# A change to a kernel

A Trainium2 kernel in raw Bass. Each change is traced through the code before it is run; then its result is given, and at the end why.

## The inputs

From the reference program:

~~~python
D_MODEL = 1024
BATCH = 1
SEQ = 256
DEPTH = 2
CHUNK = 64
GDN_HEADS = 4
GDN_DK = 128
GDN_DV = 128
CONV_K = 4
GDN_QK = GDN_HEADS * GDN_DK
GDN_V = GDN_HEADS * GDN_DV
CONV_CH = 2 * GDN_QK + GDN_V
SWA_Q_HEADS = 8
SWA_KV_HEADS = 2
SWA_HEAD_DIM = 64
SWA_Q = SWA_Q_HEADS * SWA_HEAD_DIM
SWA_KV = SWA_KV_HEADS * SWA_HEAD_DIM
WINDOW = 128
WINDOW_CHUNKS = WINDOW // CHUNK
ROT_DIM = SWA_HEAD_DIM // 4
ROPE_THETA = 500000.0
D_FF = 3584
N_EXPERTS = 8
TOP_K = 2
EPS = 1e-6
IN_SPLITS = (GDN_QK, GDN_QK, GDN_V, GDN_V, GDN_HEADS, GDN_HEADS,
             SWA_Q, SWA_KV, SWA_KV, D_MODEL, D_MODEL)
IN_WIDTH = sum(IN_SPLITS)
kernel_name = "hybrid_gdn_swa_moe_block"
~~~

The reference program's inputs, by name, type and shape:

~~~text
x: float32 [1, 256, 1024]
c: float32 [1, 1024]
positions: int32 [1, 256]
ada_w: float32 [2, 1024, 6144]
ada_b: float32 [2, 6144]
norm_mix_w: float32 [2, 1024]
norm_ffn_w: float32 [2, 1024]
w_in: float32 [2, 1024, 4872]
conv_w: float32 [2, 4, 1536]
a_log: float32 [2, 4]
dt_bias: float32 [2, 4]
gdn_norm_w: float32 [2, 128]
sinks: float32 [2, 8]
w_a_out: float32 [2, 512, 1024]
w_b_out: float32 [2, 512, 1024]
w_mix_out: float32 [2, 1024, 1024]
ffn_w_gate: float32 [1, 1024, 3584]
ffn_w_up: float32 [1, 1024, 3584]
ffn_w_down: float32 [1, 3584, 1024]
router_w: float32 [1, 1024, 8]
router_b: float32 [1, 8]
moe_w_gate: float32 [1, 8, 1024, 3584]
moe_w_up: float32 [1, 8, 1024, 3584]
moe_w_down: float32 [1, 8, 3584, 1024]
final_norm_w: float32 [1024]
~~~

## The kernel

This version passes the check below. Parts that the changes do not touch are left out, as marked.

~~~python
import math
from contextlib import ExitStack
import numpy as np
import concourse.bass as bass
from concourse import mybir
F32 = mybir.dt.float32
F32R = mybir.dt.float32r
BF16 = mybir.dt.bfloat16
I32 = mybir.dt.int32
ALU = mybir.AluOpType
ACT = mybir.ActivationFunctionType
AX = mybir.AxisListType
P = 128
EPS = 1e-6
NEG = -1e30
CHUNK = 64
ROPE_THETA = 500000.0
def build_program(nc, x, c, positions, ada_w, ada_b, norm_mix_w, norm_ffn_w, w_in, conv_w, a_log,
                  dt_bias, gdn_norm_w, sinks, w_a_out, w_b_out, w_mix_out, ffn_w_gate, ffn_w_up,
                  ffn_w_down, router_w, router_b, moe_w_gate, moe_w_up, moe_w_down, final_norm_w, out):
    D = x.shape[2]
    T = x.shape[1]
    L = ada_w.shape[0]
    KO = D // P
    TB = T // P
    LEVELS = 7
    KEYS1 = 3 * CHUNK
    H = a_log.shape[1]
    DK = P
    NQH = sinks.shape[1]
    DH = CHUNK
    G = 2
    J = NQH // G
    F = ffn_w_gate.shape[2]
    E = moe_w_gate.shape[1]
    FC = F // 512
    ROT = DH // 4
    HALF = ROT // 2
    C_SWA = 4 * H * DK + 2 * H
    C_GATE = C_SWA + NQH * DH + 2 * G * DH
    C_BA = 4 * H * DK
    CTAPS = conv_w.shape[1]
    assert (D, T, L, H, NQH, E) == (1024, 256, 2, 4, 8, 8) and F % 512 == 0
    PAD = CTAPS - 1
    RAWW = T + PAD
    RING = 6
    UW = 2048
    units = []
    NQ, NQA, FED = 12, 4, 1
    for q in range(NQA):
        for kh in range(2):
            units.append((("ada", 0, q, kh), False))
    units.append((("qkvz", 0, 0), True))
    ada0 = [("ada", 0, q, kh) for q in range(NQA, NQ) for kh in range(2)]
    def ada_units(n):
        for _ in range(n):
            units.append((ada0.pop(0), False))
    def mixer_units(l):
        for j in range(0 if l else 1, 6):
            units.append((("qkvz", l, j), True))
# ... lines 61 to 67 stand in the diff
        for j in (6, 7):
            units.append((("qkvz", l, j), True))
# ... lines 70 to 76 stand in the diff
            units.append((("wa", l, cc), True))
# ... lines 78 to 84 stand in the diff
    ada_many = [0] + [3 if i in (3, 6, 9, 11) else 2 for i in range(1, 2 * FC - 1)] + [0]
    ada_upto = [sum(ada_many[:i + 1]) // 2 for i in range(2 * FC)]
    assert sum(ada_many) == len(ada1) and ada_upto[-1] == NQ + 2
    for i in range(2 * FC):
        units.append((("fg", i), True))
        for n in range(ada_many[i]):
            if n == 1:
                units.append((("fu", i), True))
            units.append((ada1.pop(0), False))
        if ada_many[i] < 2:
            units.append((("fu", i), True))
        if i > 0:
            units.append((("fd", i - 1), True))
    units.append((("fd", 2 * FC - 1), True))
    mixer_units(1)
    u_of = {k: n for n, (k, _) in enumerate(units)}
    split_keys = [k for k, pe_ in units if pe_]
    s_of = {k: n for n, k in enumerate(split_keys)}
    U0, S0 = len(units), len(split_keys)
    MU = 6 * FC
    NS_MIX, NS_FFN, NS_MOE = 2, 3, 3
    buf_of, free_at, last_in, n_ffn = [], [], {}, 0
    for s, k in enumerate(split_keys):
        if k[0] in ("fg", "fu", "fd"):
            if n_ffn == 0:
                last_in[2] = split_keys.index(("wa", 0, 1))
            b, n_ffn = (2 - n_ffn) % NS_FFN, n_ffn + 1
        elif k == ("qkvz", 1, 0):
            b = 2
        elif k == ("mix", L - 1, 1, 1):
            b, last_in[2] = 2, split_keys.index(("wa", L - 1, 1))
        else:
            b = s % NS_MIX
        buf_of.append(b)
        free_at.append(last_in[b] + 1 if b in last_in else None)
        last_in[b] = s
    assert not ada1 and U0 % RING == 0 and MU % RING == 0 and S0 % NS_MOE == 0 and MU % NS_MOE == 0
    MOE_BUF = (1, 0, 2)
    moe_units = []
    for fc in range(FC):
        moe_units += [("g", fc, 0), ("g", fc, 1), ("u", fc, 0), ("u", fc, 1)]
        if fc > 0:
            moe_units += [("d", fc - 1, 0), ("d", fc - 1, 1)]
    moe_units += [("d", FC - 1, 0), ("d", FC - 1, 1)]
    mp = {k: n for n, k in enumerate(moe_units)}
    assert len(moe_units) == MU
    turned_after = {(mp[("d", f - 1, 0)] if f else mp[("g", 1, 0)]): f for f in range(FC)}
    def k_rows(ap):
        return ap.rearrange("(k p) n -> p k n", p=P)
    def unit_dram(key):
        kind, l = key[0], key[1]
        if kind == "ada":
            q, kh = key[2:]
            return k_rows(ada_w[l, kh * 512:(kh + 1) * 512, q * 512:(q + 1) * 512]), 4
        if kind == "qkvz":
            return k_rows(w_in[l, :, key[2] * 256:(key[2] + 1) * 256]), 8
        if kind == "swq":
            return k_rows(w_in[l, key[2] * 512:(key[2] + 1) * 512, C_SWA:C_SWA + 512]), 4
        if kind == "swkv":
            return k_rows(w_in[l, :, C_SWA + 512:C_SWA + 768]), 8
        if kind == "gate":
            return k_rows(w_in[l, :, C_GATE + key[2] * 256:C_GATE + (key[2] + 1) * 256]), 8
        if kind == "wa":
            return k_rows(w_a_out[l, :, key[2] * 512:(key[2] + 1) * 512]), 4
        if kind == "mix":
            cc, kh = key[2:]
            return k_rows(w_mix_out[l, kh * 512:(kh + 1) * 512, cc * 512:(cc + 1) * 512]), 4
        if kind in ("fg", "fu"):
            w = ffn_w_gate if kind == "fg" else ffn_w_up
            return k_rows(w[0, :, l * 256:(l + 1) * 256]), 8
        assert kind == "fd"
        return k_rows(ffn_w_down[0, l * 256:(l + 1) * 256, :]), 2
    ctx = ExitStack()
    with ctx:
        def sb(name, shape, dt=F32, where=ctx):
            return where.enter_context(nc.sbuf_tensor(name, shape, dt))
        def sem(name):
            return ctx.enter_context(nc.semaphore(name))
        ps = [ctx.enter_context(nc.psum_tensor(f"bank{b}", [P, 512], F32)) for b in range(8)]
        h_rows = nc.dram_tensor("h_rows", (T, D), F32, kind="Internal").ap()
# ... lines 165 to 464 left out
        COL_NM, COL_NF, COL_CONV = 0, L * KO, 2 * L * KO
# ... lines 466 to 476 left out
        def await_block(eng, m, b):
# ... lines 478 to 485 left out
            else:
                l, (cc, t) = m // 2, divmod(b, 4)
                if t == 3:
                    eng.wait_ge(split_used, s_of[("mix", l, cc, 1)] + 1)
                else:
                    eng.wait_ge(blk_ps, 13 * l + 3 * cc + t + 1)
# ... lines 492 to 578 left out
        def _(pool):
# ... lines 580 to 604 left out
            for lev in range(LEVELS + 1):
                w = 1 << (lev % LEVELS)
                link(pool.memset(lev_f[:], 0.0))
                v = lev_f[:].rearrange("p (b n) -> p b n", n=2 * w)
                lo_half = v[:, :, 0:w] if lev < LEVELS else v[:, :, w:2 * w]
                link(pool.memset(lo_half, 1.0))
                nb = P // (2 * w)
                first = w if lev < LEVELS else 0
                keep(lo_half, [[-2 * w, nb], [0, w]], -first, 1)
                keep(lo_half, [[2 * w, nb], [0, w]], first + w - 1, -1)
                link(pool.tensor_copy(lev_mask[:, lev, :], lev_f[:]))
# ... lines 616 to 675 left out
        def _(act):
# ... lines 677 to 694 left out
            def ahead(key, by=1):
                upto = min(s_of[key] + by, S0 - 1)
                while done[0] <= upto:
                    s = done[0]
                    u = u_of[split_keys[s]]
# ... lines 700 to 750 left out
            for l in range(L):
# ... lines 752 to 895 left out
                for cc in range(2):
                    ahead(("mix", l, cc, 0), 0)
                    act.wait_ge(y_sum_s, 2 * l + cc + 1)
                    act.copy(hT_hi[:, 4 * cc:4 * cc + 4, :], y_sum[:, 4 * cc:4 * cc + 4, :]).then_inc(y_hi_s, 1)
                ahead(("mix", l, 1, 1), 1)
# ... lines 901 to 1003 left out
        def _(pe):
# ... lines 1005 to 1012 left out
            def parts(key, k):
                pe.wait_ge(taken, u_of[key] + 1)
# ... lines 1015 to 1017 left out
            def ada_piece(l, q, bank, begun=False):
                pe.wait_ge(taken, u_of[("ada", l, q, 1)] + 1)
                for c in range(4):
                    ins = pe.matmul(ps[bank][:, 4 * q + c:4 * q + c + 1],
                                    ada_acc[:, (NQ * l + q) % 2, c * P:(c + 1) * P], ones[:, 0:1],
                                    start=not begun, stop=True, skip_group_check=begun)
                ins.then_inc(ada_ps, 1)
            def fed_rows(q, kh):
                u = u_of[("ada", 0, q, kh)]
                pe.wait_ge(landed[u % RING], landed_at[u])
                w = ring[:, u % RING, :].rearrange("p (k n) -> p k n", k=4)
                for kk in range(4 - FED, 4):
                    for c in range(4):
                        ins = pe.matmul(ps[0][:, 4 * q + c:4 * q + c + 1], w[:, kk, c * P:(c + 1) * P],
                                        c_silu[:, 4 * kh + kk:4 * kh + kk + 1],
                                        start=q == 0 and kh == 0 and kk == 4 - FED and c == 0, stop=False,
# ... lines 1034 to 1102 left out
            for l in range(L):
                if l == 0:
                    pe.wait_ge(csil, 1)
                    for q in range(NQA):
                        for kh in range(2 if q < NQA - 1 else 0):
                            fed_rows(q, kh)
# ... lines 1109 to 1119 left out
                        ada_piece(0, q, 0, True)
# ... lines 1121 to 1141 left out
                for kh in range(2):
                    wh, wl = parts(("swq", l, kh), 4)
                    for tb in range(TB):
                        for kk in range(4):
                            ko = 4 * kh + kk
# ... lines 1147 to 1151 left out
                pe.wait_ge(taken, u_of[("swkv", l)] + 1)
# ... lines 1153 to 1199 left out
                    for n in range(2 * (tb + 1)):
                        b = ps[ATT_BANK[T_TURN[tb] + n]]
                        if tb and n == 3:
                            pe.wait_ge(qkv_s, 8 * (l + 1))
                        for m in range(4):
                            h = 4 * (n % 2) + m
                            if tb and n < 2:
                                at = 4160 + h * KEYS1
                                ins = pe.transpose(b[:, m * P:(m + 1) * P], work[:, at - CHUNK:at + CHUNK], ident[:])
                            else:
                                ins = pe.transpose(b[:, m * P:(m + 1) * P],
                                                   a_s[tb][:, h, (CHUNK if tb else 0):(KEYS1 if tb else P)], ident[:])
                        ins.then_inc(att_ps, 1)
                def p_v(tb):
                    pe.wait_ge(att_a, NATT_A * l + 5 + 4 * tb)
                    for g in range(G):
                        b = ps[ATT_BANK[T_PV[tb] + g]]
                        for j in range(J):
                            h = g * J + j
                            o = b[:, j * P:(j + 1) * P]
                            if tb:
                                pe.matmul(o, a_v[CHUNK:P, 0, :], a_pt[CHUNK:P, h, :], start=True, stop=False)
                                ins = pe.matmul(o, a_v[:, 1, :], a_pt[:, NQH + h, :], start=False, stop=True)
                            else:
                                ins = pe.matmul(o, a_v[:, 0, :], a_pt[:, h, :], start=True, stop=True)
                        ins.then_inc(att_ps, 1)
                def spread(lhsT, rows, banks):
                    for tb in range(TB):
                        ins = pe.matmul(ps[banks + tb][:], lhsT, rows[:, tb, :], start=True, stop=True)
                    ins.then_inc(maps, 1)
                def k_products(other, banks):
                    for tb in range(TB):
                        for h in range(H):
                            ins = pe.matmul(ps[banks + tb][:, h * P:(h + 1) * P], kT[:, h, tokens(tb)],
                                            other[:, h, tokens(tb)], start=True, stop=True)
                    ins.then_inc(lat, 1)
                pe.wait_ge(grow_s, 2 * l + 1)
                spread(after_blk[:], g_rows[0], 6)
                pe.wait_ge(att_a, NATT_A * l + 3)
                scores(0)
                scores(1)
                two_blocks(("qkvz", l, 7), 3)
                turn_p(0)
                pe.wait_ge(qkn_s, 2 * l + 1)
                pe.wait_ge(pe_s, TB * (l + 1))
                k_products(kT, 6)
                p_v(0)
                turn_p(1)
                pe.wait_ge(att_a, NATT_A * l + 6)
                one_block(("gate", l, 0), 0, 0)
                p_v(1)
                pe.wait_ge(lat_s, 2 * l + 1)
                for tb in range(TB):
                    for h in range(H):
                        ins = pe.transpose(ps[6 + tb][:, h * P:(h + 1) * P], LT[:, tb * H + h, :], ident[:])
                ins.then_inc(l0_ps, 1)
                pe.wait_ge(qkn_s, 2 * l + 2)
                pe.wait_ge(att_d, NATT_D * l + 2)
                k_products(qT, 4)
                one_block(("gate", l, 0), 0, 1)
                if l == 0:
                    ada_piece(0, 4, 1)
                pe.wait_ge(inv0, l + 1)
                for lev in range(1, LEVELS):
                    for tb in range(TB):
                        if lev > 1:
                            pe.wait_ge(xx_s, 12 * l + 2 * (lev - 2) + tb + 1)
                        for h in range(H):
                            n = tb * H + h
                            ins = pe.matmul(ps[4 + tb][:, h * P:(h + 1) * P], LT[:, n, :], X[:, n, :],
                                            start=True, stop=True)
                        ins.then_inc(u_ps, 1)
                    if lev == 1:
                        spread(ones[:], g_rows[0], 2)
                        pe.wait_ge(grow_s, 2 * (l + 1))
                        spread(ones[:], g_rows[1], 6)
                    if lev > 1:
                        for tb in range(TB):
                            for h in range(H):
                                ins = pe.transpose(ps[2 + tb][:, h * P:(h + 1) * P], X[:, tb * H + h, :], ident[:])
# ... lines 1280 to 1286 stand in the diff
                        pe.wait_ge(xx_s, 12 * l + 10)
                        for n in range(4):
                            if n == 2:
                                pe.wait_ge(u_s, 12 * (l + 1))
                            src = (vT, kT)[n // 2]
                            for h in range(H):
                                ins = pe.transpose(ps[(6, 7, 4, 5)[n]][:, h * P:(h + 1) * P],
                                                   src[:, h, tokens(n % 2)], ident[:])
                            ins.then_inc(tok_ps, 1)
                    if lev == 1:
                        pe.wait_ge(exps_s, 6 * (l + 1))
                    for tb in range(TB):
                        pe.wait_ge(u_s, 12 * l + 2 * (lev - 1) + tb + 1)
                        if lev > 1:
                            pe.wait_ge(xt_s, 10 * l + 2 * (lev - 2) + tb + 1)
                        for h in range(H):
                            n = tb * H + h
                            if lev < LEVELS - 1:
                                ins = pe.matmul(ps[6 + tb][:, h * P:(h + 1) * P], XT[:, n, :], U[:, n, :],
                                                start=True, stop=True)
                            else:
                                ins = pe.matmul(ps[2 + tb][:, h * P:(h + 1) * P], U[:, n, :], XT[:, n, :],
                                                start=True, stop=True)
                        ins.then_inc(xu_ps, 1)
                pe.wait_ge(xx_s, 12 * (l + 1))
                pe.wait_ge(tok_s, 4 * (l + 1))
                def half_branch(name, cc, banks, xh, xl, half):
                    wh, wl = parts((name, l, cc), 4)
                    for t in (2 * half, 2 * half + 1):
                        for k in range(4):
                            ins = by_channel(ps[banks[half]][:, (t % 2) * T:(t % 2 + 1) * T],
                                             wh[:, k, t * P:(t + 1) * P], wl[:, k, t * P:(t + 1) * P],
                                             xh[:, k, :], xl[:, k, :], k == 0, k == 3)
                    if half == 1:
                        ins.then_inc(split_used, 1)
                def branch(*args):
                    half_branch(*args, 0)
                    half_branch(*args, 1)
                def gate_piece(i):
                    t, third = divmod(i, 3)
                    wh, wl = parts(("gate", l, 7), KO)
                    for ko in ((0, 1, 2), (3, 4, 5), (6, 7))[third]:
                        ins = by_channel(ps[3][:, t * T:(t + 1) * T], wh[:, ko, t * P:(t + 1) * P],
                                         wl[:, ko, t * P:(t + 1) * P], hT_hi[:, ko, :], hT_lo[:, ko, :],
                                         ko == 0, ko == KO - 1)
                    if i == 5:
                        ins.then_inc(split_used, 1)
                def new_values(n, src):
                    for h in range(H):
                        ins = pe.matmul(ps[5][:, h * P:(h + 1) * P], XT[:, n * H + h, :], src[:, h, :],
                                        start=True, stop=True)
                    ins.then_inc(vn_ps, 1)
                new_values(0, v_tok[:, 0])
                gate_piece(0)
                pe.wait_ge(vn_s, TB * l + 1)
                for h in range(H):
                    ins = pe.matmul(ps[6][:, h * P:(h + 1) * P], k_tok[:, 0, h, :], v_new[:, h, :],
                                    start=True, stop=True)
                ins.then_inc(su_ps, 1)
                for h in range(H):
                    ins = pe.matmul(ps[7][:, h * P:(h + 1) * P], v_new[:, h, :], AT[:, h, :], start=True, stop=True)
                ins.then_inc(o_ps, 1)
                pe.wait_ge(st_s, l + 1)
                for h in range(H):
                    ins = pe.matmul(ps[4][:, h * P:(h + 1) * P], KB[:, h, tokens(1)], state[:, h, :],
                                    start=True, stop=True)
                ins.then_inc(ks_ps, 1)
                for h in range(H):
                    pe.matmul(ps[6][:, h * P:(h + 1) * P], state[:, h, :], qT[:, h, tokens(1)],
                              start=h == 0, stop=False, skip_group_check=True)
                pe.wait_ge(res_s, l + 1)
                new_values(1, resid)
                gate_piece(1)
                pe.wait_ge(vn_s, TB * (l + 1))
                for h in range(H):
                    ins = pe.matmul(ps[6][:, h * P:(h + 1) * P], v_new[:, h, :], AT[:, H + h, :],
                                    start=False, stop=True, skip_group_check=True)
                ins.then_inc(o_ps, 1)
                gate_piece(2)
                gate_piece(3)
                pe.wait_ge(osq_s, l + 1)
                for n in range(2):
                    ins = pe.matmul(ps[4 + n][:], ones[:], o_sq[:, 2 * n:2 * n + 2, :].rearrange("p a b -> p (a b)"),
                                    start=True, stop=True)
                ins.then_inc(on_ps, 1)
                gate_piece(4)
                gate_piece(5)
                half_branch("wb", 0, (2, 3), ob_hi, ob_lo, 0)
# ... lines 1375 to 1386 stand in the diff
                pe.wait_ge(yb_s, 4 * l + 2)
                half_branch("wa", 1, (4, 5), oa_hi, oa_lo, 1)
                for kh in range(2):
                    pe.wait_ge(y_s, 2 * l + kh + 1)
                    for cc in range(2):
                        wh, wl = parts(("mix", l, cc, kh), 4)
                        for t in range(4):
                            if l == 0 and kh == 0 and cc == 1 and t == 3:
                                pe.wait_ge(yb_s, 4)
                            b = 4 * cc + t
                            for kk in range(4):
                                ko = 4 * kh + kk
                                ins = by_channel(out_block(mix_at[l], b), wh[:, kk, t * P:(t + 1) * P],
                                                 wl[:, kk, t * P:(t + 1) * P], hT_hi[:, ko, :], hT_lo[:, ko, :],
                                                 ko == 0 and mix_at[l][b][1] == 0, ko == KO - 1, True)
                            if t == 3:
                                ins.then_inc(split_used, 1)
                            elif kh == 1:
                                ins.then_inc(blk_ps, 1)
                            if l == 0 and kh == 0 and cc == 1 and t == 3:
                                ada_piece(0, 9, 1)
                            if l == L - 1 and kh == 1 and cc == 1 and t == 1:
                                for ko in range(4):
                                    logits(ko)
                if l == 0:
                    square_sums(1, 4, f_sq, (6, 0, 1, 7), lambda: None)
                    warm(7, 2)
                    def f_down(i):
                        wh, wl = parts(("fd", i), 2)
                        pe.wait_ge(fhl_s, i + 1)
                        for b in range(KO):
                            for ft in range(2):
                                ins = by_channel(out_block(ffn_at, b), wh[:, ft, b * P:(b + 1) * P],
                                                 wl[:, ft, b * P:(b + 1) * P], f_hi[i % 2][:, ft, :], f_lo[i % 2][:, ft, :],
                                                 i == 0 and ft == 0 and ffn_at[b][1] == 0,
                                                 i == 2 * FC - 1 and ft == 1, True)
                            if i == 2 * FC - 1 and b < KO - 1:
                                ins.then_inc(blk_ps, 1)
                        ins.then_inc(split_used, 1)
                    for i in range(2 * FC):
                        if i:
                            pe.wait_ge(fs_s, i)
                        if i:
                            two_blocks(("fg", i), 0)
                        else:
                            rising_blocks(("fg", 0), 0, 1)
                        if i:
                            pe.wait_ge(fh_s, i)
                        two_blocks(("fu", i), 1)
                        if i:
                            f_down(i - 1)
                        for n in range(ada_upto[i - 1] if i else 0, ada_upto[i]):
                            if n == 2:
                                pe.wait_ge(ada_s, 3)
                            ada_piece(*((0, NQ - 2 + n) if n < 2 else (1, n - 2)), 3)
                        if i == 1:
                            pe.wait_ge(upper_s, 1)
                            pe.matmul(ps[3][:, P:2 * P], ones[:], upper[:], start=True, stop=True)
                            pe.matmul(ps[3][:, 2 * P:2 * P + 2], upper[:], ones[:, 0:2], start=True,
                                      stop=True).then_inc(logit_ps, 1)
                    pe.wait_ge(fs_s, 2 * FC)
                    f_down(2 * FC - 1)
                    square_sums(2, 0, f_sq, (6, 7, 0), lambda: None)
            def turn_back(n):
                half, tb = divmod(n, TB)
                pe.wait_ge(res_b, 2 * KO + 4 * (half + 1))
                for k in range(4):
                    ins = pe.transpose(ps[(0, 2, 3, 1)[n]][:, k * P:(k + 1) * P], xT[:, 4 * half + k, tokens(tb)], ident[:])
                ins.then_inc(raw_ps, 1)
            def token_sums(ko, sq_x):
                for tb in range(TB):
                    ins = pe.matmul(ps[5][:, tb:tb + 1], sq_x[:, ko, tokens(tb)], ones[:, 0:1],
                                    start=ko == 6 and tb == 0, stop=ko == KO - 1, skip_group_check=True)
                return ins
            e_sq = e_xn[:].rearrange("p b (k t) -> p (b k) t", t=T)
            logits(4)
            logits(5)
            logits(6)
            pe.wait_ge(sqs, 14)
            token_sums(6, e_sq)
# ... lines 1467 to 1584 left out
        def _(dve):
# ... lines 1586 to 1597 left out
            def take(u):
# ... lines 1599 to 1612 left out
                l, q, kh = key[1:]
# ... lines 1614 to 1616 left out
                if kh == 0 and n >= 2:
                    dve.wait_ge(ada_ps, n - 1)
                if kh == 1:
                    dve.wait_ge(taken, u_of[("ada", l, q, 0)] + 1)
                w = ring[:, u % RING, :].rearrange("p (k n) -> p k n", k=4)
                mine = 4 - FED if n < NQA - 1 else 4
                for kk in range(mine):
                    ck = c_silu[:, 4 * kh + kk:4 * kh + kk + 1]
                    if kh == 0 and kk == 0:
# ... lines 1626 to 1632 left out
            def take_upto(u):
                while done[0] <= u:
                    take(done[0])
                    done[0] += 1
            def ahead(key, by=1):
                take_upto(u_of[split_keys[min(s_of[key] + by, S0 - 1)]])
# ... lines 1639 to 1754 left out
            take_upto(u_of[("ada", 0, 1, 0)])
# ... lines 1756 to 1759 left out
            take_upto(u_of[("ada", 0, NQA - 1, 1)])
            for l in range(L):
# ... lines 1762 to 1776 left out
                for j in range(6):
# ... lines 1778 to 1784 left out
                    for tap in range(CTAPS):
                        for t in range(2):
                            cc = COL_CONV + l * CTAPS * 12 + tap * 12 + 2 * j + t
                            src = raw[j % 2][:, t, tap:tap + T]
                            if tap == 0:
                                ins = dve.tensor_scalar(cv[j % 2][:, t, :], src, cols[:, cc:cc + 1], None, ALU.mult)
                            else:
                                dve.wait_ge(dve_c, at[t])
                                ins = dve.scalar_tensor_tensor(cv[j % 2][:, t, :], src, cols[:, cc:cc + 1],
# ... lines 1794 to 1863 left out
                link(ins)
                divide(1)
                link(dve.tensor_tensor(X, X, wide(incl_blk[:], [P, TB * H, P], 1), ALU.mult))
                ahead(("gate", l, 0), 0)
                masked(0, LT, XT, 6)
                dve.scalar_tensor_tensor(qT, qT, float(DK) ** -0.5, rinv[:, 0:4, :], ALU.mult, ALU.mult).then_inc(qkn_s, 1)
                out_low(0)
                eye = wide(ident[:], [P, TB * H, P], 1)
                dve.wait_ge(qkn_s, 2 * l + 2)
                dve.wait_ge(lat_s, 2 * l + 1)
                link(dve.tensor_tensor(U, LT, wide(lev_mask[:, LEVELS, :], [P, TB * H, P], 1), ALU.mult))
                link(dve.tensor_tensor(XT, eye, U, ALU.subtract))
                out_low(1)
                dve.wait_ge(l0_ps, l + 1)
                for tb in range(TB):
                    ins = dve.tensor_tensor(U[:, tb * H:(tb + 1) * H, :],
                                            ps[6 + tb][:].rearrange("p (h c) -> p h c", h=H),
                                            wide(lev_mask[:, 0, :], [P, H, P], 1), ALU.mult)
                link(ins)
                masked(1, AT, X, 4)
                dve.wait_ge(lat_s, 2 * l + 2)
                dve.tensor_tensor(X, eye, U, ALU.subtract).then_inc(inv0, 1)
                ahead(("gate", l, 1), 0)
                for lev in range(1, LEVELS):
                    for tb in range(TB):
                        heads = slice(tb * H, (tb + 1) * H)
                        dve.wait_ge(u_ps, 12 * l + 2 * (lev - 1) + tb + 1)
                        if lev > 1:
                            dve.wait_ge(xu_ps, 12 * l + 2 * (lev - 2) + tb + 1)
                        dve.tensor_tensor(U[:, heads, :], ps[4 + tb][:].rearrange("p (h c) -> p h c", h=H),
                                          wide(lev_mask[:, lev, :], [P, H, P], 1), ALU.mult).then_inc(u_s, 1)
                    ahead(("gate", l, lev + 1), 0)
                    if lev == 2:
                        dve.wait_ge(exps_s, 6 * (l + 1))
                        dve.tensor_tensor(KB, kT, EG, ALU.mult)
                    if lev == 3:
                        dve.tensor_tensor(kT, kT, ED, ALU.mult)
                    if lev == 4:
                        dve.tensor_tensor(qT, qT, EG, ALU.mult).then_inc(kgb_s, 1)
                    for tb in range(TB):
                        heads = slice(tb * H, (tb + 1) * H)
                        dve.wait_ge(xu_ps, 12 * l + 2 * (lev - 1) + tb + 1)
                        to, bank = (X, 6 + tb) if lev < LEVELS - 1 else (XT, 2 + tb)
                        dve.tensor_tensor(to[:, heads, :], to[:, heads, :],
                                          ps[bank][:].rearrange("p (h c) -> p h c", h=H),
                                          ALU.subtract).then_inc(xx_s, 1)
                ahead(("gate", l, 7), 0)
                dve.wait_ge(vn_ps, TB * l + 1)
                dve.tensor_tensor(v_new, ps[5][:].rearrange("p (h d) -> p h d", h=H),
                                  wide(gb[:, 1, 0, :], [P, H, P], 2), ALU.mult).then_inc(vn_s, 1)
                dve.wait_ge(su_ps, l + 1)
                dve.tensor_copy(state.rearrange("p h d -> p (h d)"), ps[6][:]).then_inc(st_s, 1)
                dve.wait_ge(ks_ps, l + 1)
                dve.tensor_tensor(resid.rearrange("p h d -> p (h d)"), v_tok[:, 1].rearrange("p h d -> p (h d)"),
                                  ps[4][:], ALU.subtract).then_inc(res_s, 1)
                dve.wait_ge(vn_ps, TB * l + 2)
                dve.tensor_tensor(v_new, ps[5][:].rearrange("p (h d) -> p h d", h=H),
                                  wide(gb[:, 1, 1, :], [P, H, P], 2), ALU.mult).then_inc(vn_s, 1)
                def gated(br, cc, banks, to):
                    product((("wa", "wb")[br], l, cc), 0)
                    for n in range(2):
                        got = ps[banks[n]][:].rearrange("p (a b) -> p a b", a=2)
                        gate = gate_sb[:, 8 * br + 4 * cc + 2 * n:8 * br + 4 * cc + 2 * n + 2, :]
                        ins = dve.tensor_tensor(to[:, 2 * n:2 * n + 2, :], got, gate, ALU.mult)
                    ins.then_inc(yb_s, 1)
                ahead(("wb", l, 0), 0)
                dve.wait_ge(gate_s, 8 * (l + 1))
                dve.wait_ge(o_ps, TB * (l + 1))
                ahead(("wb", l, 1), 0)
                dve.wait_ge(on_s, l + 1)
                gn = cols[:, COL_GN + l:COL_GN + l + 1]
                link(dve.scalar_tensor_tensor(OT, OT, gn, o_r, ALU.mult, ALU.mult))
                dve.tensor_tensor(OT, OT, zT, ALU.mult).then_inc(oaf, 1)
                ahead(("wa", l, 0), 0)
                dve.wait_ge(oa_h, l + 1)
                dve.tensor_tensor(oa_lo[:], OT, f32(oa_hi[:]), ALU.subtract).then_inc(oa_s, 1)
                gated(1, 0, (2, 3), y_sum[:, 0:4, :])
                gated(1, 1, (0, 5), y_sum[:, 4:8, :])
                ahead(("wa", l, 1), 0)
                for cc in range(2):
# ... lines 1944 to 1951 stand in the diff
                    ahead(("mix", l, cc, 0), 0)
                    dve.wait_ge(y_hi_s, 2 * l + cc + 1)
                    dve.tensor_tensor(hT_lo[:, half, :], y_sum[:, half, :], f32(hT_hi[:, half, :]),
                                      ALU.subtract).then_inc(y_s, 1)
                ahead(("mix", l, 1, 1), 0)
                if l == 0:
                    ada_columns(0, 1, NQA, NQ - 2)
                    dve.wait_ge(ada_s, 2)
                    norm_scale(1)
                    ahead(("fg", 0), 0)
                    add_blocks(1, 2, f_sq)
                else:
                    gate_diag(1, l, 5, e_xf[:])
                    low(0, 0)
                    add_blocks(3, 2, e_xn[:].rearrange("p b (k t) -> p (b k) t", t=T))
                if l == 0:
                    modulate(1, f_tmp)
                    for i in range(2 * FC):
                        ahead(("fg", i), 2)
                        dve.wait_ge(fs_s, i + 1)
                        product(("fu", i), 2)
                        if i:
                            dve.wait_ge(fhh_s, i)
                        dve.tensor_tensor(f_h[:].rearrange("p a b -> p (a b)"), f_g[i % 2][:].rearrange("p a b -> p (a b)"),
                                          ps[1][:], ALU.mult).then_inc(fh_s, 1)
                        dve.wait_ge(fhh_s, i + 1)
                        dve.tensor_tensor(f_lo[i % 2][:], f_h[:], f32(f_hi[i % 2][:]), ALU.subtract).then_inc(fhl_s, 1)
                        if i == 3:
                            dve.wait_ge(logit_ps, 1)
                            dve.tensor_copy(slots[:], ps[3][:, P:2 * P])
                            for tb in range(TB):
                                dve.tensor_scalar(tok_c[:, tb, 0:1], ps[3][:, 2 * P:2 * P + 1], float(tb * P), None, ALU.add)
                            dve.tensor_scalar(spare, ps[3][:, 2 * P:2 * P + 1], float(2 * T), None, ALU.add)
                            dve.tensor_scalar(spare_n, ps[3][:, 2 * P:2 * P + 1], -1.0, -float(2 * T), ALU.mult, ALU.add)
                            link(dve.tensor_scalar(rsm[:, 0, :], ps[3][:, P:P + E], -1.0, float(E), ALU.mult, ALU.add))
                            ada_columns(0, 3, NQ - 2, NQ)
                            dve.wait_ge(ada_s, 3)
                    ada_columns(1, 3, 0, NQ)
                    dve.wait_ge(ada_s, 4)
                    norm_scale(2)
                    fold_router()
                    ahead(("fd", 2 * FC - 1), 0)
                    ahead(("qkvz", 1, 0), 0)
                    add_blocks(2, 5, f_sq)
            by_tok = [P, TB, E]
            dve.wait_ge(rstd3_s, 1)
            dve.reciprocal(stat[:, 4:6], stat[:, 2:4]).then_inc(rec3_s, 1)
            dve.wait_ge(rec3_s, 1)
            dve.wait_ge(logit_ps, 2)
            for tb in range(TB):
                ins = dve.scalar_tensor_tensor(lg[:, 0, tb, :], ps[4][:, tb * E:(tb + 1) * E], stat[:, 4 + tb:5 + tb],
                                               rb2[:], ALU.mult, ALU.add)
            link(ins)
            def first_max(src, top, dst):
                link(dve.tensor_reduce(top, src, AX.X, ALU.max))
                link(dve.tensor_tensor(lg[:, 1], src, top.to_broadcast(by_tok), ALU.is_equal))
                link(dve.tensor_tensor(lg[:, 1], lg[:, 1], wide(rsm[:, 0, :], by_tok, 1), ALU.mult))
                link(dve.tensor_reduce(lg[:, 10, :, 0:1], lg[:, 1], AX.X, ALU.max))
                link(dve.tensor_tensor(dst, lg[:, 1], lg[:, 10, :, 0:1].to_broadcast(by_tok), ALU.is_equal))
            top1, top2 = lg[:, 5, :, 0:1], lg[:, 11, :, 0:1]
            first_max(lg[:, 0], top1, lg[:, 2])
            link(dve.scalar_tensor_tensor(lg[:, 3], lg[:, 2], NEG, lg[:, 0], ALU.mult, ALU.add))
            first_max(lg[:, 3], top2, lg[:, 4])
            dve.tensor_tensor(lg[:, 6], lg[:, 2], lg[:, 4], ALU.add).then_inc(sel_s, 1)
            dve.tensor_tensor(lg[:, 8, :, 0:1], top2, top1, ALU.subtract).then_inc(lg_s, 1)
            dve.wait_ge(sel_s, 1)
            dve.wait_ge(pos_ps, 1)
            link(dve.scalar_tensor_tensor(lg[:, 1], ps[5][:, 0:TB * E].rearrange("p (t e) -> p t e", t=TB), 1.0,
                                          lg[:, 6], ALU.add, ALU.mult))
            link(dve.tensor_scalar(slot_of[:, :, 0:E], lg[:, 1], -1.0, None, ALU.add))
            for tb in range(TB):
                ins = dve.tensor_scalar(e_pw[:, tb, :], slots[:], slot_of[:, tb, 0:1], stat[:, 4 + tb:5 + tb],
                                        ALU.is_equal, ALU.mult)
            ins.then_inc(p_s, 1)
            dve.tensor_copy(rsm[:, 1, :], ps[5][:, 2 * E:3 * E])
            low(0, 1)
            def perm(item, n):
                dve.tensor_copy(tok_c[:, :, 2:3], next_of[:, :, bass.ds(item, 1)])
                dve.tensor_copy(cur[:, 0, :].unsqueeze(2), slot_of[:, :, bass.ds(item, 1)]).then_inc(cur_s, 1)
                dve.wait_ge(cur_s, n)
# ... lines 2032 to 2230 left out
~~~

## The check

Each version is built for the chip and then run in the instruction-level simulator with its race detector on. The run must end, and the outputs must be finite and agree with the reference within bounds. A version can fail by a data race, a semaphore race, a deadlock, NaN or inf, wrong values, a read of memory that it has not written, or a refusal by the build. The simulator fills memory that was never written with NaN and refuses most reads of bytes that still belong to an earlier tile.

## Change 1, to the kernel above

~~~diff
--- before.py
+++ after.py
@@ -61,7 +61,7 @@
         for kh in range(2):
             units.append((("swq", l, kh), True))
         if l == 0:
-            ada_units(2)
+            ada_units(1)
         units.append((("swkv", l), True))
         if l == 0:
             ada_units(1)
@@ -70,7 +70,7 @@
         for j in range(8):
             units.append((("gate", l, j), True))
             if l == 0:
-                ada_units((0, 1, 1, 1, 1, 1, 1, 1)[j])
+                ada_units((1, 1, 1, 1, 1, 1, 1, 2)[j])
         for cc in range(2):
             units.append((("wb", l, cc), True))
         for cc in range(2):
@@ -78,7 +78,7 @@
         for kh in range(2):
             for cc in range(2):
                 units.append((("mix", l, cc, kh), True))
-                if l == 0 and kh == 0:
+                if l == 0 and (kh, cc) == (0, 1):
                     ada_units(1)
     mixer_units(0)
     ada1 = ada0 + [("ada", 1, q, kh) for q in range(NQ) for kh in range(2)]
@@ -1280,7 +1280,7 @@
                             ins.then_inc(xt_ps, 1)
                     pe.wait_ge(gate_s, 8 * l + lev)
                     two_blocks(("gate", l, lev), 0)
-                    if l == 0 and lev in (2, 4):
+                    if l == 0 and lev % 2 == 0:
                         ada_piece(0, 4 + lev // 2, 1)
                     if lev == LEVELS - 1:
                         pe.wait_ge(kgb_s, l + 1)
@@ -1375,12 +1375,10 @@
                 pe.wait_ge(gate_s, 8 * (l + 1))
                 half_branch("wb", 0, (2, 3), ob_hi, ob_lo, 1)
                 if l == 0:
-                    ada_piece(0, 7, 1)
+                    ada_piece(0, 8, 1)
                 half_branch("wb", 1, (0, 5), ob_hi, ob_lo, 0)
                 pe.wait_ge(ln2_s, 2 * (l + 1))
                 half_branch("wb", 1, (0, 5), ob_hi, ob_lo, 1)
-                if l == 0:
-                    ada_piece(0, 8, 1)
                 pe.wait_ge(oa_s, l + 1)
                 branch("wa", 0, (6, 7), oa_hi, oa_lo)
                 half_branch("wa", 1, (4, 5), oa_hi, oa_lo, 0)
@@ -1944,8 +1942,6 @@
                     half = slice(4 * cc, 4 * cc + 4)
                     if cc:
                         dve.wait_ge(y_sum_s, 2 * l + 1)
-                        if l == 0:
-                            take_upto(u_of[("mix", 0, 0, 0)] + 1)
                     gated(0, cc, ((6, 7), (4, 5))[cc], y_tmp)
                     dve.wait_ge(yb_s, 4 * l + 3 + cc)
                     dve.tensor_tensor(y_sum[:, half, :], y_sum[:, half, :], y_tmp, ALU.add).then_inc(y_sum_s, 1)
~~~

### Trace

1. Hunks in order.
 - Units, first mixer slot: `ada_units(2)` becomes 1 before `swkv`.
 - Gate tuple: `(0,1,1,1,1,1,1,1)` becomes `(1,1,1,1,1,1,1,2)`.
 - Mix: one ada unit after (kh,cc)=(0,1) instead of two over kh=0. Ring slots move, and with them `u_of`.
 - PE: `ada_piece(0, 4 + lev // 2, 1)` now also at lev 6 (piece 7, bank 1 columns 28..31, `ada_ps`).
 - PE: piece 8 takes piece 7's old place after wb0; the place after wb1 is empty.
 - DVE: `take_upto(u_of[("mix", 0, 0, 0)] + 1)` is removed.

2. Totals. Old: 2+1+7+2=12. New: 1+1+9+1=12. `ada0` starts with 16 entries, so 4 remain (q 10, 11). `len(ada1)` stays 28, `U0` is unchanged, and the asserts on `ada_many` and `U0 % RING` give what they gave. The order of `split_keys` is untouched, so `buf_of`, `free_at` and `s_of` do not move.

3. New layer 0 order: swq0, swq1, 4.0, swkv, 4.1, qkvz6, qkvz7, g0, 5.0, g1, 5.1, g2, 6.0, g3, 6.1, g4, 7.0, g5, 7.1, g6, 8.0, g7, 8.1, 9.0, wb0, wb1, wa0, wa1, mix00, mix10, 9.1, mix01, mix11 (mix named cc, kh). The pieces issue on PE as 4 (after g0), 5, 6, 7 (lev 2, 4, 6), 8 (after wb0), 9.

4. Does each piece find its unit taken? `ada_piece` waits `taken` past (q,1). Piece 4: 4.1 precedes g0, which PE has already consumed. Piece 5 at lev 2: 5.1 is taken by `ahead(("gate", l, lev + 1), 0)` at DVE lev 1. Piece 6: 6.1 at DVE lev 3. Piece 7 at PE lev 6: 7.1 precedes g6, taken at DVE lev 5, and `two_blocks` of gate 6 comes first. Piece 8: 8.1 precedes wb0. Each is available.

5. Can DVE block in return? `if kh == 0 and n >= 2: dve.wait_ge(ada_ps, n - 1)`, reading n as the piece index. 5.0 needs 4, before the loop. 6.0 at DVE lev 2 needs 5: piece 4, ahead of PE's `inv0` wait. 7.0 at DVE lev 4 needs 6: piece 5, PE lev 2. 8.0 at DVE lev 6 needs 7: piece 6, PE lev 4. 9.0 at `ahead(("wb", l, 0), 0)` needs 8: piece 7, PE lev 6. None of those pieces waits on a later DVE action, so no cycle appears here.

6. Piece 9 after the removed line. 9.0 is already taken before wb0. 9.1 is taken by `ahead(("mix", l, 1, 1), 0)`, which follows both `y_s` increments. PE at kh=0, cc=1, t=3 waits for it, having incremented `split_used` for mix10 first. mix01 needs mix00 released and mix11 needs mix10 released; both increments precede piece 9. No loop.

7. Is the `ada_acc` double buffer safe? Piece 7 reads slot 1; 9.0 writes slot 1 only after `ada_ps` 8. 8.0 writes slot 0 after piece 6 at count 7. 8.1 and 9.0, now neighbours, use slots 0 and 1. Counts still run 1..10 in order.

8. Ring deadlock through ACT? wb0 reuses the slot of unit six back, now 7.1 (formerly g5). wb0's split buffer already needs g6 used, and 7.1 is taken before g6. mix00 goes back to 8.1 and mix10 to 9.0, both taken before wb0. fg0 goes back to wa1. The DMA issue lines and ACT's earlier calls are left out.

9. Bank 1 at lev 6: is a reader live? The Trainium skill, on PSUM, makes access to one bank and quadrant by two engines at the same time an error, even at different columns. Gate blocks 0 to 6 go to bank 0 and gate 7 to bank 3; this level's products use 2..7, and `gated` reads (2,3), (0,5), (6,7), (4,5). Pieces 4, 5 and 6 already write bank 1 at earlier points. ACT's reads are left out. Each column is its own start=True, stop=True matmul, so cleared bits lose no sum. `ada_columns(0, 1, NQA, NQ - 2)` stands after the mix work; its wait line is left out, but its count target need not change.

10. Waits lost with the removed take: among them an ada wait and `taken` order. `dve.wait_ge(y_sum_s, 2 * l + 1)` stays and protects `y_tmp` before its rewrite.

11. Weighing: no fault was reached. The riskiest access is 9.0's overwrite of `ada_acc` slot 1, closed by the `ada_ps` wait of 8 and piece 7 at lev 6. The forecast is a pass, with residual risk in unprinted ACT and DMA lines.

Verdict before the run: it passes the check (chance of passing: 88 in 100).

### Result

The version passed the check. It also gave the right result on a Trainium2 chip.

## Why change 1 passed

A near version deadlocked:

~~~text
DeadlockException: Deadlock detected!
simulate(): machine quiescent with 54 timeline(s) still parked — deadlock:
  core 0 I-1127: parked on SemWait { wait: SyncWait { sync_type: semaphore, id: 173, ant_name: Some("swa_copied"), wait_mode: sem_ge_imm, wait_value: Some(12), wait_reg: None }, receive_overhead_ns: 35 }
  core 0 I-11394: parked on SemWait { wait: SyncWait { sync_type: semaphore, id: 124, ant_name: Some("ada_cols_in_psum"), wait_mode: sem_ge_imm, wait_value: Some(8), wait_reg: None }, receive_overhead_ns: 7 }
[cut]
~~~

From that version to this one:

~~~diff
--- before.py
+++ after.py
@@ -1281,5 +1281,5 @@
                     pe.wait_ge(gate_s, 8 * l + lev)
                     two_blocks(("gate", l, lev), 0)
-                    if l == 0 and lev in (2, 4):
+                    if l == 0 and lev % 2 == 0:
                         ada_piece(0, 4 + lev // 2, 1)
                     if lev == LEVELS - 1:
@@ -1376,10 +1376,8 @@
                 half_branch("wb", 0, (2, 3), ob_hi, ob_lo, 1)
                 if l == 0:
-                    ada_piece(0, 7, 1)
+                    ada_piece(0, 8, 1)
                 half_branch("wb", 1, (0, 5), ob_hi, ob_lo, 0)
                 pe.wait_ge(ln2_s, 2 * (l + 1))
                 half_branch("wb", 1, (0, 5), ob_hi, ob_lo, 1)
-                if l == 0:
-                    ada_piece(0, 8, 1)
                 pe.wait_ge(oa_s, l + 1)
                 branch("wa", 0, (6, 7), oa_hi, oa_lo)
~~~

The riskiest place is unit 9.0. The new order puts it between the last gate unit and `wb` 0, so `ahead(("wb", l, 0), 0)` takes it first. With n = 9, `dve.wait_ge(ada_ps, n - 1)` asks for 8, that is, pieces 0 to 7 issued and complete on PE.

Here piece 7 runs at `lev` 6, under `if l == 0 and lev % 2 == 0:`. It needs only unit 7.1, which precedes gate 6 and which DVE takes during its level 5. The count therefore reaches 8 without `wb` 0.

In the near version piece 7 stood after both halves of `half_branch("wb", 0, ...)`. Those need `wb` 0 taken (`pe.wait_ge(taken, u_of[key] + 1)`), while DVE could not pass 9.0 to take it until piece 7 had run: a cycle. The message shows I-11394 parked on "ada_cols_in_psum" at 8; likely this is that DVE wait on `ada_ps`. The "swa_copied" wait at 12 is likely a consequence.

The old kernel held 9.0 back until after `mix` (0, 0), behind pieces 7 and 8. The rule comes from the code: a unit's take must not precede, in DVE order, what PE needs to issue the piece it waits for.

The trace in hindsight. The forecast was right. Step 5 decided it: "9.0 at `ahead(("wb", l, 0), 0)` needs 8: piece 7, PE lev 6", which is the very wait the near version could not meet; step 4 showed that piece 7's own unit is ready. The recounts agree: 12 units, 4 left over, `len(ada1)` 28, the six-back ring slots, and `ada_ps` reaching 10. Steps 8 and 9 rested on left-out ACT and DMA lines; the check's pass settles those doubts in the simulator, and the right result on the chip was reported separately.

To carry over. When units in an in-order take queue move earlier, find for each the semaphore count its take waits for, and check that the PE instruction giving that count needs nothing queued behind the unit.
